# A change to a kernel

A Trainium2 kernel in Tile. Each change is traced through the code before it is run; then its result is given, and at the end why.

## The inputs

From the reference program:

~~~python
D_MODEL = 1024
BATCH = 1
SEQ = 512
DEPTH = 1
GRID_W = 64
CTX_LEN = 256
EPS = 1e-6
N_MOD = 6
SGU_WIDTH = 1024
SGU_CHUNK = 128
SGU_GROUPS = 8
SGU_GROUP_DIM = SGU_WIDTH // SGU_GROUPS
GLA_HEADS = 4
GLA_KEY_DIM = D_MODEL // 2
GLA_VAL_DIM = D_MODEL
GLA_HEAD_K = GLA_KEY_DIM // GLA_HEADS
GLA_HEAD_V = GLA_VAL_DIM // GLA_HEADS
GLA_RANK = 16
GLA_GATE_NORMALIZER = 16.0
GLA_CHUNK = 64
D_FF = 2816
CONV_K = 3
IN_SPLITS = (SGU_WIDTH, SGU_WIDTH, GLA_KEY_DIM, GLA_VAL_DIM, D_MODEL, D_MODEL, GLA_KEY_DIM, GLA_VAL_DIM, 2 * GLA_RANK)
D_IN = sum(IN_SPLITS)
OFF_KVG = sum(IN_SPLITS[:6])
kernel_name = "hybrid_sgu_gla_convglu_prefix_dit"
_drawn_inputs = setup_inputs
def setup_inputs(seed: int = 0) -> dict:
    key = jax.random.key(seed)
    ks = jax.random.split(key, 32)
    def nrm(k, shape, scale):
        return jax.random.normal(k, shape, jnp.float32) * scale
    def gain(k, shape):
        return 1.0 + nrm(k, shape, 0.1)
    D = D_MODEL
    return {
        "x": nrm(ks[0], (BATCH, SEQ, D), 1.0),
        "c": nrm(ks[1], (BATCH, D), 1.0),
        "ctx": nrm(ks[2], (BATCH, CTX_LEN, D), 1.0),
        "c_ctx": nrm(ks[3], (D,), 1.0),
        "w_ada": nrm(ks[4], (DEPTH, D, N_MOD * D), 0.5 * D ** -0.5),
        "b_ada": nrm(ks[5], (DEPTH, N_MOD * D), 0.01),
        "norm1_g": gain(ks[6], (DEPTH, D)),
        "norm2_g": gain(ks[7], (DEPTH, D)),
        "w_in": nrm(ks[8], (DEPTH, D, D_IN), D ** -0.5),
        "sgu_ln_g": gain(ks[9], (DEPTH, SGU_WIDTH)),
        "sgu_ln_b": nrm(ks[10], (DEPTH, SGU_WIDTH), 0.01),
        "sgu_w": nrm(ks[11], (DEPTH, SGU_GROUPS, SGU_CHUNK, SGU_CHUNK), 0.5 * SGU_CHUNK ** -0.5),
        "sgu_b": gain(ks[12], (DEPTH, SGU_GROUPS, SGU_CHUNK)),
        "gla_w2": nrm(ks[13], (DEPTH, 2, GLA_RANK, GLA_KEY_DIM), GLA_RANK ** -0.5),
        "gla_b2": nrm(ks[14], (DEPTH, 2, GLA_KEY_DIM), 0.1),
        "gla_norm_g": gain(ks[15], (DEPTH, GLA_VAL_DIM)),
        "w_br_a": nrm(ks[16], (DEPTH, SGU_WIDTH, D), SGU_WIDTH ** -0.5),
        "w_br_b": nrm(ks[17], (DEPTH, GLA_VAL_DIM, D), GLA_VAL_DIM ** -0.5),
        "w_o": nrm(ks[18], (DEPTH, D, D), D ** -0.5),
        "ffn_w_up": nrm(ks[19], (DEPTH, D, 2 * D_FF), D ** -0.5),
        "ffn_conv_w": nrm(ks[20], (DEPTH, CONV_K, CONV_K, D_FF), 1.0 / CONV_K),
        "ffn_conv_b": nrm(ks[21], (DEPTH, D_FF), 0.01),
        "ffn_w_down": nrm(ks[22], (DEPTH, D_FF, D), D_FF ** -0.5),
        "final_norm_g": gain(ks[23], (D,)),
    }
def setup_inputs(seed=0):
    import zlib
    import numpy as np
    out = dict(_drawn_inputs(seed))
    spreads = {}
    factors = {'ctx': 4.032,
     'c_ctx': 6.136,
     'b_ada': 5.034,
     'sgu_ln_g': 8.0,
     'sgu_ln_b': 64.0,
     'sgu_b': 4.652,
     'gla_w2': 2.708,
     'gla_b2': 8.0,
     'gla_norm_g': 5.028,
     'ffn_conv_b': 31.983}
    for name, (base, spread) in spreads.items():
        noise = np.random.default_rng([zlib.crc32(name.encode()), seed]).standard_normal(out[name].shape)
        drawn = base * np.exp(spread * noise) if base else spread * noise
        out[name] = __import__('jax').numpy.asarray(drawn.astype(out[name].dtype))
    for name, factor in factors.items():
        out[name] = (out[name] * factor).astype(out[name].dtype)
    return out
~~~

## The kernel

This version passes the check below. Parts that the changes do not touch are left out, as marked.

~~~python
from contextlib import ExitStack
import concourse.bass as bass
import concourse.tile as tile
from concourse import mybir
from concourse.masks import make_identity
from concourse._compat import with_exitstack
F32 = mybir.dt.float32
F32R = mybir.dt.float32r
BF16 = mybir.dt.bfloat16
U32 = mybir.dt.uint32
AF = mybir.ActivationFunctionType
ALU = mybir.AluOpType
AX = mybir.AxisListType
P = 128
D = 1024
S = 512
LC = 256
KT = 8
NH = 4
FF = 2816
FT = 22
GW = 64
EPS = 1e-6
O_U, O_VS, O_Q, O_R, O_GA, O_GB, O_K, O_V, O_LR = 0, 1024, 2048, 2560, 3584, 4608, 5632, 6144, 7168
HEAP = 44
LATE = 27
AHEAD = 3
@with_exitstack
def backbone_kernel(
    stack: ExitStack,
    tc: tile.TileContext,
    x, c, ctx, c_ctx, w_ada, b_ada, norm1_g, norm2_g, w_in, sgu_ln_g, sgu_ln_b, sgu_w, sgu_b,
    gla_w2, gla_b2, gla_norm_g, w_br_a, w_br_b, w_o, ffn_w_up, ffn_conv_w, ffn_conv_b,
    ffn_w_down, final_norm_g, out,
):
    nc = tc.nc
    V, A, G, T = nc.vector, nc.scalar, nc.gpsimd, nc.tensor
    cp = stack.enter_context(tc.tile_pool(name="cp", bufs=1))
    wp = stack.enter_context(tc.tile_pool(name="wp", bufs=5))
    hp = stack.enter_context(tc.tile_pool(name="hp", bufs=HEAP))
    lp = stack.enter_context(tc.tile_pool(name="lp", bufs=LATE))
    sp = stack.enter_context(tc.tile_pool(name="sp", bufs=8))
    pm = stack.enter_context(tc.tile_pool(name="pm", bufs=4, space=bass.MemoryType.PSUM))
    pg = stack.enter_context(tc.tile_pool(name="pg", bufs=4, space=bass.MemoryType.PSUM))
    cnt = [0]
    def nm(s):
        cnt[0] += 1
        return f"{s}_{cnt[0]}"
    def heap(shape, dt=F32, s="h"):
        return hp.tile(shape, dt, tag="h", name=nm(s))
    def late(shape, dt=F32, s="l"):
        return lp.tile(shape, dt, tag="l", name=nm(s))
    def small(n, s="s"):
        return sp.tile([P, n], F32, tag=f"sm{n}", name=nm(s))
    def mm():
        return pm.tile([P, 512], F32, tag="mm", name=nm("mm"))
    def gl():
        return pg.tile([P, 512], F32, tag="gl", name=nm("gl"))
    def const(shape, s, dt=F32):
        return cp.tile(shape, dt, tag=s, name=s)
    dma = nc.sync.dma_start
    ident = const([P, P], "ident")
    make_identity(nc, ident)
    ones = const([P, P], "ones")
    G.memset(ones, 1.0)
    maskf = const([P, P], "maskf")
    G.affine_select(out=maskf, in_=ones, pattern=[[1, P]], base=0, channel_multiplier=-1,
                    compare_op=ALU.is_ge, fill=0.0)
    maskb = const([P, P], "maskb")
    G.affine_select(out=maskb, in_=ones, pattern=[[-1, P]], base=0, channel_multiplier=1,
                    compare_op=ALU.is_ge, fill=0.0)
    eps_t = const([P, 1], "eps_t")
    G.memset(eps_t, EPS)
    one_t = const([P, 1], "one_t")
    G.memset(one_t, 1.0)
    masks = (maskf.bitcast(U32), maskb.bitcast(U32))
    r8 = lambda ap: ap.rearrange("(a p) -> a p", p=P)
    adma = nc.scalar.dma_start
    A.preload_act_table_set("natural_log_exp_and_others")
    rows_a = late([72, P], s="rows")
    for o, ap in ((0, c[0]), (8, c_ctx), (16, norm1_g[0]), (24, b_ada[0])):
        adma(rows_a[o:o + ap.shape[0] // P, :], r8(ap))
    def tok_load(ap, n, pool):
        tiles = []
        for t in range(n):
            pair = [pool([P, 512], s="xin") for _ in range(2)]
            for hf in range(2):
                dma(pair[hf], ap[t * P:(t + 1) * P, hf * 512:(hf + 1) * 512])
            tiles.append(pair)
        return tiles
    xin = tok_load(x[0], 4, heap)
    specs = []
    def w_cols(w, c0, n=P, k0=0, kn=KT):
        specs.append((w[k0 * P:(k0 + kn) * P, c0:c0 + n].rearrange("(k p) c -> p k c", p=P), kn, n))
    wi = w_in[0]
    FIRST = [(O_LR, 32), (O_K, P), (O_Q, P), (O_K + P, P), (O_Q + P, P)]
    for h in range(NH):
        if h >= 2:
            w_cols(wi, O_K + h * P)
            w_cols(wi, O_Q + h * P)
        w_cols(wi, O_V + h * 256, 256, 0, 4)
        w_cols(wi, O_V + h * 256, 256, 4, 4)
    for q in range(4):
        w_cols(wi, O_VS + q * 256, 256, 0, 4)
        w_cols(wi, O_VS + q * 256, 256, 4, 4)
    for j in range(KT):
        w_cols(wi, O_U + j * P)
    for j in range(KT):
        w_cols(wi, O_GA + j * P)
        w_cols(w_br_a[0], j * P)
    for j in range(KT):
        w_cols(wi, O_R + j * P)
    for j in range(KT):
        w_cols(wi, O_GB + j * P)
        w_cols(w_br_b[0], j * P)
    for q in range(4):
        w_cols(w_o[0], q * 256, 256, 0, 4)
        w_cols(w_o[0], q * 256, 256, 4, 4)
    for f in range(FT):
        w_cols(ffn_w_up[0], f * P)
        w_cols(ffn_w_up[0], FF + f * P)
    for half in range(2):
        for k in range(FT // 2):
            w_cols(ffn_w_down[0], half * 512, 512, 2 * k, 2)
    raws, splits = {}, {}
    pos = [0, 0, 0]
    def stream_load(upto):
        while pos[0] < min(upto, len(specs)):
            i = pos[0]
            ap, kn, n = specs[i]
            raw = wp.tile([P, kn, n], F32, tag="raw", name=nm("raw"), bufs=4)
            dma(raw, ap)
            raws[i] = raw
            pos[0] += 1
    def stream_split(upto):
        while pos[1] < min(upto, len(specs)):
            i = pos[1]
            stream_load(i + 1)
            _, kn, n = specs[i]
            raw = raws.pop(i)
            wh = wp.tile([P, kn, n], F32R, tag="wh", name=nm("wh"))
            wl = wp.tile([P, kn, n], F32R, tag="wl", name=nm("wl"))
            A.copy(wh, raw)
            V.tensor_tensor(wl, raw, wh.bitcast(F32), op=ALU.subtract)
            splits[i] = (wh, wl)
            pos[1] += 1
    def weights():
        i = pos[2]
        pos[2] += 1
        stream_split(i + 2)
        stream_load(i + 1 + AHEAD)
        return splits.pop(i)
    NG = 4
    KG = KT // NG
    CG = KG * P
    fw = []
    for i, (c0, n) in enumerate(FIRST):
        wn = 96 if n == 32 else n
        raw = const([P, KT, n], "raw0") if i == 0 else wp.tile([P, KT, n], F32, tag="raw", name=nm("raw"), bufs=4)
        fw.append((raw, wp.tile([P, KT, wn], F32R, tag="wh", name=nm("wh")),
                   wp.tile([P, KT, wn], F32R, tag="wl", name=nm("wl"))))
    def ada_load(g):
        wa = []
        for kp in range(4):
            for kind in range(2):
                t_ = late([P, 2, CG], s="wa")
                c0 = kind * D + g * CG
                dma(t_, w_ada[0, kp * 256:(kp + 1) * 256, c0:c0 + CG].rearrange("(k p) c -> p k c", p=P))
                wa.append(t_)
        return wa
    def first_load(g):
        for (raw, _, _), (c0, n) in zip(fw, FIRST):
            dma(raw[:, g * KG:(g + 1) * KG, :],
                wi[g * CG:(g + 1) * CG, c0:c0 + n].rearrange("(k p) c -> p k c", p=P))
    was = {0: ada_load(0)}
    first_load(0)
    was[1] = ada_load(1)
    first_load(1)
    rows_b = late([40, P], s="rows")
    for o, ap in ((0, norm2_g[0]), (8, sgu_ln_g[0]), (16, sgu_ln_b[0]), (24, gla_norm_g[0])):
        G.dma_start(rows_b[o:o + 8, :], r8(ap))
    G.dma_start(rows_b[32:40, :], gla_b2[0].rearrange("d (h p) -> (d h) p", p=P))
    w2r = []
    for d in range(2):
        raw = late([96, 512], s="w2r")
        G.memset(raw, 0.0)
        for m in range(3):
            G.dma_start(raw[32 * m + 16 * d:32 * m + 16 * d + 16, :], gla_w2[0, d])
        w2r.append(raw)
    bg = []
    def tick(n=1):
        for _ in range(n):
            while bg:
                try:
                    next(bg[0])
                    break
                except StopIteration:
                    bg.pop(0)
    def drain():
        while bg:
            tick()
    def split_act(src, n=512, s="a", lo_pool=heap):
        hi = heap([P, n], F32R, s=s + "h")
        lo = lo_pool([P, n], F32R, s=s + "l")
        V.tensor_copy(hi, src)
        V.tensor_tensor(lo, src, hi.bitcast(F32), op=ALU.subtract)
        return hi, lo
    def prod_cm(ps, w, acts, c0=0, n=512):
        wh, wl = w
        for k in range(KT):
            ah, al = acts[k]
            for i, (a, b) in enumerate(((wh, ah), (wh, al), (wl, ah))):
                T.matmul(ps, a[:, k, :], b[:, c0:c0 + n], start=(k == 0 and i == 0),
                         stop=(k == KT - 1 and i == 2))
    def prod_tm(ps, w2, acts, t):
        for k in range(KT):
            wh, wl = w2[k // 4]
            ah, al = acts[k]
            for i, (a, b) in enumerate(((ah, wh), (ah, wl), (al, wh))):
                T.matmul(ps, a[:, t * P:(t + 1) * P], b[:, k % 4, :], start=(k == 0 and i == 0),
                         stop=(k == KT - 1 and i == 2))
    def rstd_of(ss, n, dim):
        r = small(n, "rstd")
        A.activation(r, ss, AF.Sqrt, bias=eps_t, scale=1.0 / dim)
        V.reciprocal(r, r)
        return r
    def columns(rows, n, name):
        ps = mm()
        T.transpose(ps[:, :n], rows, ident[:n, :n])
        cols_ = const([P, n], name)
        V.tensor_copy(cols_, ps[:, :n])
        return cols_
    vec_a = columns(rows_a, 72, "vec_a")
    cT, n1g, bada = vec_a[:, 0:16], vec_a[:, 16:24], vec_a[:, 24:72]
    warm = mm()
    for i in range(10):
        T.matmul(warm[:, :256], ones, ident.unsqueeze(1).to_broadcast([P, 2, P]), start=True, stop=True)
    wsb = small(1, "warm")
    V.tensor_copy(wsb, warm[:, 0:1])
    sg = small(16, "sg")
    A.activation(sg, cT, AF.Exp, scale=-1.0)
    V.tensor_scalar(sg, sg, 1.0, None, op0=ALU.add)
    V.reciprocal(sg, sg)
    cs = const([P, KT, 32], "cs")
    V.memset(cs, 0.0)
    V.tensor_tensor(cs[:, :, 0], cT[:, 0:8], sg[:, 0:8], op=ALU.mult)
    V.tensor_tensor(cs[:, :, 1], cT[:, 8:16], sg[:, 8:16], op=ALU.mult)
    def rstd_ln(ss, n, dim):
        v, r, t_ = small(n, "v"), small(n, "r"), small(n, "t")
        V.tensor_scalar(v, ss, 1.0 / dim, EPS, op0=ALU.mult, op1=ALU.add)
        A.activation(r, v, AF.Ln)
        A.activation(r, r, AF.Exp, scale=-0.5)
        V.tensor_tensor(t_, r, r, op=ALU.mult)
        V.scalar_tensor_tensor(t_, t_, -0.5, v, op0=ALU.mult, op1=ALU.mult)
        V.scalar_tensor_tensor(r, t_, 1.5, r, op0=ALU.add, op1=ALU.mult)
        return r
    def norm_in(tiles, n):
        ss = small(2 * n, "ss")
        for t in range(n):
            for hf in range(2):
                junk = heap([P, 512], BF16, s="junk")
                ia = A.activation(junk, tiles[t][hf], AF.Square, accum_out=ss[:, hf * n + t:hf * n + t + 1])
        V.tensor_tensor(ss[:, 0:n], ss[:, 0:n], ss[:, n:2 * n], op=ALU.add)
        rs = rstd_ln(ss[:, 0:n], n, D)
        for hf in range(2):
            for t in range(n):
                if t % 3 == 2:
                    A.mul(tiles[t][hf], tiles[t][hf], rs[:, t:t + 1])
                else:
                    iv = V.tensor_scalar(tiles[t][hf], tiles[t][hf], rs[:, t:t + 1], None, op0=ALU.mult)
        return ia, iv
    ia, iv = norm_in(xin, 4)
    selm = const([P, 4], "selm")
    for i in range(4):
        V.tensor_tensor(selm[:, i:i + 1], ident[:, 32 * (i // 2) + i % 2:32 * (i // 2) + i % 2 + 1],
                        ident[:, 64 + 32 * (i // 2) + i % 2:64 + 32 * (i // 2) + i % 2 + 1], op=ALU.add)
    bsc1 = const([P, 8], "bsc1")
    V.tensor_scalar(bsc1, bada[:, 8:16], 1.0, None, op0=ALU.add)
    am, bm_ = const([P, KT, 2], "am"), const([P, KT, 2], "bm")
    def first_split(g):
        ks = slice(g * KG, (g + 1) * KG)
        for raw, wh, wl in fw:
            if raw.shape[2] == 32:
                for m in range(3):
                    cm = slice(32 * m, 32 * m + 32)
                    A.copy(wh[:, ks, cm], raw[:, ks, :])
                    V.tensor_tensor(wl[:, ks, cm], raw[:, ks, :], wh[:, ks, cm].bitcast(F32), op=ALU.subtract)
            else:
                A.copy(wh[:, ks, :], raw[:, ks, :])
                V.tensor_tensor(wl[:, ks, :], raw[:, ks, :], wh[:, ks, :].bitcast(F32), op=ALU.subtract)
    hx, hc = [], []
    def ada_group(g, wa):
        xps = []
        for k in range(g * KG, (g + 1) * KG):
            ps = (mm, gl)[g > 0]()
            for t in range(4):
                T.transpose(ps[:, t * P:(t + 1) * P], xin[t][k // 4][:, (k % 4) * P:(k % 4 + 1) * P], ident)
            xps.append(ps)
        aps = gl()
        for kp in range(4):
            for kk in range(2):
                for kind in range(2):
                    j = kind + 2 * kk
                    T.matmul(aps[32 * j:32 * j + 32, :CG], cs[:, 2 * kp + kk, :], wa[2 * kp + kind][:, kk, :],
                             start=(kp == 0), stop=(kp == 3), tile_position=(0, 32 * j))
        asb = heap([P, CG], s="asb")
        V.tensor_copy(asb, aps[:, :CG])
        sel = gl()
        for b in range(KG):
            T.matmul(sel[:, b * 4:b * 4 + 4], asb[:, b * P:(b + 1) * P], selm, start=True, stop=True)
        sv = sel[:, :4 * KG].rearrange("p (b k r) -> p b k r", b=KG, k=2)
        ks = slice(g * KG, (g + 1) * KG)
        V.tensor_tensor(am[:, ks, :], sv[:, :, 1, :], bsc1[:, ks].unsqueeze(2).to_broadcast([P, KG, 2]), op=ALU.add)
        V.tensor_tensor(am[:, ks, :], am[:, ks, :], n1g[:, ks].unsqueeze(2).to_broadcast([P, KG, 2]), op=ALU.mult)
        V.tensor_tensor(bm_[:, ks, :], sv[:, :, 0, :], bada[:, ks].unsqueeze(2).to_broadcast([P, KG, 2]), op=ALU.add)
        for k in range(g * KG, (g + 1) * KG):
            f = heap([P, S], s="hf")
            A.activation(f, xps[k % KG], AF.Identity, bias=bm_[:, k, 0:1], scale=am[:, k, 0:1])
            hx.append(split_act(f, S, "hx"))
    def ctx_turn(k2):
        ps = gl()
        for kk in range(2):
            k = 2 * k2 + kk
            for t in range(2):
                o = kk * 256 + t * P
                T.transpose(ps[:, o:o + P], cin[t][k // 4][:, (k % 4) * P:(k % 4 + 1) * P], ident)
        f = heap([P, 2, LC], s="hcf")
        hi = heap([P, 2, LC], F32R, s="hch")
        lo = heap([P, 2, LC], F32R, s="hcl")
        for kk in range(2):
            k = 2 * k2 + kk
            A.activation(f[:, kk, :], ps[:, kk * 256:(kk + 1) * 256], AF.Identity, bias=bm_[:, k, 1:2],
                         scale=am[:, k, 1:2])
            hc.append((hi[:, kk, :], lo[:, kk, :]))
        V.tensor_copy(hi, f)
        V.tensor_tensor(lo, f, hi.bitcast(F32), op=ALU.subtract)
    with tc.issue_after(ia.ins), tc.issue_after(iv.ins):
        first_split(0)
    ada_group(0, was.pop(0))
    fps = [mm(), mm(), mm(), mm(), gl()]
    for g in range(NG):
        if g + 2 < NG:
            was[g + 2] = ada_load(g + 2)
            first_load(g + 2)
        if g == 1:
            cin = tok_load(ctx[0], 2, late)
        if g == 2:
            norm_in(cin, 2)
        if g + 1 < NG:
            first_split(g + 1)
        for i, (raw, wh, wl) in enumerate(fw):
            if i == 3 and g + 1 < NG:
                ada_group(g + 1, was.pop(g + 1))
            if i >= 1 and g == NG - 1:
                ctx_turn(i - 1)
            n = wh.shape[2]
            for k in range(g * KG, (g + 1) * KG):
                ah, al = hx[k]
                for z, (a, b) in enumerate(((wh, ah), (wh, al), (wl, ah))):
                    T.matmul(fps[i][:n, :], a[:, k, :], b, start=(k == 0 and z == 0), stop=(k == KT - 1 and z == 2))
    vec_b = columns(rows_b, 40, "vec_b")
    n2g, lng, lnb, gng, b2 = (vec_b[:, 8 * i:8 * i + 8] for i in range(5))
    def lr_stack(dst, ps):
        V.tensor_copy(dst, ps)
        V.tensor_tensor(dst[64:96, :], ps[64:96, :], dst[64:96, :].bitcast(F32), op=ALU.subtract)
    w2s = []
    for d in range(2):
        raw = w2r[d]
        st = late([96, 512], F32R, s="w2s")
        V.tensor_copy(st, raw)
        V.tensor_tensor(st[32:64, :], raw[32:64, :], st[32:64, :].bitcast(F32), op=ALU.subtract)
        w2s.append(st)
    pmask = []
    for d in range(2):
        t_ = late([P, 4, P], s="pmask")
        G.memset(t_, 0.0)
        pmask.append(t_)
    lrx = heap([96, S], F32R, s="lrx")
    lrc = heap([96, LC], F32R, s="lrc")
    tc.keep_in_program_order(A.preload_act_table_set("natural_log_exp_and_others"))
    lr_stack(lrx, fps[0][:96, :])
    QS = float(P) ** -0.5
    kxs, qxs = {}, {}
    for i, (store, h) in enumerate(((kxs, 0), (qxs, 0), (kxs, 1), (qxs, 1))):
        t_ = heap([P, S], s="kq")
        if store is qxs:
            A.mul(t_, fps[i + 1], QS)
        else:
            V.tensor_copy(t_, fps[i + 1])
        store[h] = t_
    o_tok = []
    oss = const([P, NH, 4], "oss")
    heads = [dict() for _ in range(NH)]
    def gate_col(h):
        return ([b2[:, d * 4 + h:d * 4 + h + 1] for d in range(2)],
                [w2s[d][:, h * P:(h + 1) * P] for d in range(2)])
    def step_zc(h):
        S_ = heads[h]
        bcol, wz = gate_col(h)
        zc = gl()
        for d in range(2):
            T.matmul(zc[:, d * LC:(d + 1) * LC], wz[d], lrc, start=True, stop=True)
        l = heap([P, 2, LC], s="lc")
        m = heap([P, 2, LC], s="mc")
        for d in range(2):
            zd = zc[:, d * LC:(d + 1) * LC]
            A.activation(l[:, d, :], zd, AF.Abs, bias=bcol[d])
            V.tensor_scalar(m[:, d, :], zd, bcol[d], 0.0, op0=ALU.add, op1=ALU.min)
        A.activation(l, l, AF.Exp, scale=-1.0)
        A.activation(l, l, AF.Ln, bias=one_t)
        for d in range(2):
            suf = heap([P, LC + 1], s="suf")
            if d == 0:
                V.memset(suf[:, LC:LC + 1], 0.0)
                V.tensor_tensor_scan(suf[:, LC - 1::-1], m[:, 0, ::-1], l[:, 0, ::-1], 0.0, op0=ALU.add,
                                     op1=ALU.subtract)
                e_in = suf[:, 1:LC + 1]
            else:
                V.memset(suf[:, 0:1], 0.0)
                V.tensor_tensor_scan(suf[:, 1:LC + 1], m[:, 1, :], l[:, 1, :], 0.0, op0=ALU.add, op1=ALU.subtract)
                e_in = suf[:, 0:LC]
            A.activation(l[:, d, :], e_in, AF.Exp, scale=1.0 / 16)
        S_["ec"] = l
    def step_zx(h):
        S_ = heads[h]
        bcol, wz = gate_col(h)
        zx = []
        for d in range(2):
            z = gl()
            T.matmul(z, wz[d], lrx, start=True, stop=True)
            zx.append(z)
        lx, mx = [], []
        for d in range(2):
            l_ = heap([P, 4, P], s="lx")
            A.activation(l_, zx[d], AF.Abs, bias=bcol[d])
            m_ = heap([P, 4, P], s="mx")
            V.tensor_scalar(m_, zx[d], bcol[d], 0.0, op0=ALU.add, op1=ALU.min)
            lx.append(l_)
            mx.append(m_)
        for t_ in lx:
            A.activation(t_, t_, AF.Exp, scale=-1.0)
        for t_ in lx:
            A.activation(t_, t_, AF.Ln, bias=one_t)
        S_["dec"], S_["eq"], S_["ek"] = [], [], []
        for d in range(2):
            bc = heap([P, 4, P], s="bc")
            for i in range(4):
                r = slice(None, None, 1 if d == 0 else -1)
                V.tensor_tensor_scan(bc[:, i, r], mx[d][:, i, r], lx[d][:, i, r], 0.0, op0=ALU.add, op1=ALU.subtract)
            mid, last = (63, 127) if d == 0 else (64, 0)
            bmid, blast = bc[:, :, mid], bc[:, :, last]
            dec = small(4, "dec")
            V.tensor_tensor(dec, blast, bmid, op=ALU.subtract)
            if d == 0:
                V.tensor_tensor(dec[:, 0:3], dec[:, 0:3], bc[:, 1:4, mid], op=ALU.add)
                V.tensor_copy(dec[:, 3:4], bc[:, 0, mid:mid + 1])
            else:
                V.tensor_tensor(dec[:, 1:4], dec[:, 1:4], bc[:, 0:3, mid], op=ALU.add)
                V.tensor_copy(dec[:, 0:1], bc[:, 3, mid:mid + 1])
            V.tensor_tensor(mx[d], bc, bmid.unsqueeze(2).to_broadcast([P, 4, P]), op=ALU.subtract)
            A.activation(dec, dec, AF.Exp, scale=1.0 / 16)
            A.activation(lx[d], mx[d], AF.Exp, scale=1.0 / 16)
            A.activation(bc, mx[d], AF.Exp, scale=-1.0 / 16)
            S_["dec"].append(dec)
            S_["eq"].append(lx[d])
            S_["ek"].append(bc)
    def step_decay(h, kx, qx, kc):
        S_ = heads[h]
        v4 = lambda ap: ap.rearrange("p (i t) -> p i t", i=4)
        S_["q"], S_["k"] = [], []
        for d in range(2):
            V.tensor_tensor(S_["ek"][d], v4(kx), S_["ek"][d], op=ALU.mult)
            V.tensor_tensor(S_["eq"][d], v4(qx), S_["eq"][d], op=ALU.mult)
            S_["k"].append(S_["ek"][d])
            S_["q"].append(S_["eq"][d])
        V.tensor_tensor(S_["ec"], S_["ec"], kc.unsqueeze(1).to_broadcast([P, 2, LC]), op=ALU.mult)
    def step_transpose(h):
        S_ = heads[h]
        tp = gl()
        for d in range(2):
            for t in range(2):
# ... lines 482 to 493 left out
    def step_scores(h):
        S_ = heads[h]
        for d in range(2):
            sc = gl()
            for i in range(4):
                T.matmul(sc[:, i * P:(i + 1) * P], S_["k"][d][:, i, :], S_["q"][d][:, i, :], start=True, stop=True)
            V.copy_predicated(pmask[d], masks[d].unsqueeze(1).to_broadcast([P, 4, P]),
                              sc.rearrange("p (i t) -> p i t", i=4))
        pt = heap([P, 4, P], s="pt")
        V.tensor_tensor(pt, pmask[0], pmask[1], op=ALU.add)
        S_["pt"] = pt
    def step_s0(h):
        S_ = heads[h]
        S_["st"] = []
        for d in range(2):
            s0 = gl()
            for t in range(2):
                T.matmul(s0[:, :256], S_["kcT"][:, 2 * d + t, :], S_["vc"][:, t, :], start=(t == 0), stop=(t == 1))
            st = [heap([P, 2, 256], s="st"), heap([P, 2, 256], s="st")]
            S_["st"].append([st[i // 2][:, i % 2, :] for i in range(4)])
            f = 3 if d == 0 else 0
            A.activation(S_["st"][d][0 if d == 0 else 3], s0[:, :256], AF.Copy, scale=S_["dec"][d][:, f:f + 1])
    def step_u(h):
        S_ = heads[h]
        for n in range(3):
            for d in range(2):
                i, j = (n, n + 1) if d == 0 else (3 - n, 2 - n)
                u = gl()
                T.matmul(u[:, :256], S_["kT"][d][:, i, :], S_["vx"][i // 2][:, i % 2, :], start=True, stop=True)
                tmp = heap([P, 256], s="stt")
                V.tensor_tensor(tmp, u[:, :256], S_["st"][d][i], op=ALU.add)
                V.tensor_scalar(S_["st"][d][j], tmp, S_["dec"][d][:, i:i + 1], None, op0=ALU.mult)
    def step_o(h, part):
        S_ = heads[h]
# ... lines 528 to 542 left out
    def hook():
        if hooks:
            f = hooks.pop(0)
            f[0](*f[1:])
    kcs = {}
    def ctx_k(h, w):
        ps = mm()
        prod_cm(ps[:, :LC], w, hc, 0, LC)
        kcs[h] = heap([P, LC], s="kc")
        A.copy(kcs[h], ps[:, :LC])
    step_zx(0)
    ps = mm()
# ... lines 555 to 602 left out
    def sgu_turn(i):
        ps = gl()
        for g in range(4):
            T.transpose(ps[:, g * P:(g + 1) * P], sw[i][:, g, :], ident)
        V.tensor_copy(swT[i], ps)
    def sgu_bias(i):
        ps = gl()
        T.matmul(ps, ones, swT[i], start=True, stop=True)
        for g in range(4):
            V.scalar_tensor_tensor(sgb[i][:, g, :], ps[:, g * P:(g + 1) * P],
                                   lnb[:, 4 * i + g:4 * i + g + 1], sgb[i][:, g, :], op0=ALU.mult, op1=ALU.add)
# ... lines 614 to 617 left out
    def vs_view(q, t):
        return vraw[q][t // 2][:, t % 2, :]
    for q in range(4):
        w2 = (weights(), weights())
        vraw.append([late([P, 2, 256], s="vr") for _ in range(2)])
# ... lines 623 to 634 left out
    A.activation(var, var, AF.Sqrt, bias=eps_t, scale=1.0)
# ... lines 636 to 643 left out
    def o_scale(h):
        for t in range(4):
            ov = o_tok[h][t // 2][:, t % 2, :]
            V.tensor_scalar(ov, ov, ors[:, h, t:t + 1], None, op0=ALU.mult)
    def o_turn(h):
        for hv in range(2):
            ps = gl()
            for t in range(4):
                T.transpose(ps[:, t * P:(t + 1) * P], o_tok[h][t // 2][:, t % 2, hv * P:(hv + 1) * P], ident)
            t_ = late([P, S], s="ot")
            j = 2 * h + hv
            A.mul(t_, ps, gng[:, j:j + 1])
            o_t.append(t_)
    bc_g = {}
    cols = {}
    def ada2():
        for part in range(2):
# ... lines 661 to 696 left out
    def sgu_part(j, ug):
        ps = gl()
        for t in range(4):
            T.matmul(ps[:, t * P:(t + 1) * P], vsn[j][:, t, :], swT[j // 4][:, j % 4, :], start=True, stop=True)
        s_ = heap([P, 4, P], s="sg")
        V.scalar_tensor_tensor(s_, ps.rearrange("p (t r) -> p t r", t=4), lng[:, j:j + 1],
                               sgb[j // 4][:, j % 4, :].unsqueeze(1).to_broadcast([P, 4, P]), op0=ALU.mult, op1=ALU.add)
        V.tensor_tensor(ug, s_.rearrange("p t r -> p (t r)"), ug, op=ALU.mult)
        a_act.append(split_act(ug, s="a"))
# ... lines 706 to 708 left out
        ps = mm()
# ... lines 710 to 724 left out
        ps = mm()
# ... lines 726 to 730 left out
        ps = mm()
        prod_cm(ps, w, a_act)
        V.tensor_tensor(sga, ps, sga, op=ALU.mult)
        t1.append(sga)
        tick(2)
    for j in range(KT):
        w = weights()
        ps = mm()
# ... lines 739 to 741 left out
        V.tensor_tensor(sr, o_t[j], sr, op=ALU.mult)
        V.tensor_tensor(sr, ps, sr, op=ALU.mult)
        ob.append(split_act(sr, s="ob"))
        tick(2)
    mg = []
    for j in range(KT):
        w = weights()
        ps = mm()
        prod_cm(ps, w, hx)
        sgb_ = heap([P, S], s="sgb")
        A.activation(sgb_, ps, AF.Sigmoid)
        tick(2)
        w = weights()
        ps = mm()
        prod_cm(ps, w, ob)
        V.tensor_tensor(sgb_, ps, sgb_, op=ALU.mult)
        V.tensor_tensor(sgb_, sgb_, t1[j], op=ALU.add)
        mg.append(split_act(sgb_, s="mg", lo_pool=late))
        tick(2)
    drain()
    am2 = const([P, 8], "am2")
    V.tensor_scalar(am2, cols["sc"], 1.0, None, op0=ALU.add)
    V.tensor_tensor(am2, am2, n2g, op=ALU.mult)
    bm2 = cols["sh"]
    x1 = []
    for t in range(4):
        row = []
        for hf in range(2):
            t_ = late([P, 512], s="x1")
            dma(t_, x[0, t * P:(t + 1) * P, hf * 512:(hf + 1) * 512])
            row.append(t_)
        x1.append(row)
    crow = [late([110, P], s="crow") for _ in range(2)]
    cw = ffn_conv_w[0].rearrange("a b (f p) -> (a b f) p", p=P)
    dma(crow[0], cw[0:110])
    dma(crow[1][0:88, :], cw[110:198])
    dma(crow[1][88:110, :], r8(ffn_conv_b[0]))
    ccol = const([P, 220], "ccol")
    for i in range(2):
        ps = gl()
        T.transpose(ps[:, :110], crow[i], ident[:110, :110])
        V.tensor_copy(ccol[:, i * 110:(i + 1) * 110], ps[:, :110])
    ss2 = const([P, 4, 4], "ss2")
    h2 = [(heap([P, S], F32R, s="h2h"), heap([P, S], F32R, s="h2l")) for _ in range(KT)]
    def norm2_tok(t):
        s_ = small(1, "n2s")
        V.reduce_sum(s_, ss2[:, t, :], axis=AX.X)
        r = rstd_of(s_, 1, D)
        xs = [heap([P, 512], s="xs") for _ in range(2)]
        for hf in range(2):
            V.tensor_scalar(xs[hf], x1[t][hf], r, None, op0=ALU.mult)
        return xs
    xs_t = []
    def norm2_half(hf):
        for k2 in range(4):
            ps = gl()
            for kk in range(2):
                k = 2 * k2 + kk
                for tt in range(2):
                    o = kk * 256 + tt * P
                    T.transpose(ps[:, o:o + P], xs_t[2 * hf + tt][k // 4][:, (k % 4) * P:(k % 4 + 1) * P], ident)
            f = heap([P, 512], s="h2f")
            for kk in range(2):
                k = 2 * k2 + kk
                fk = f[:, kk * 256:(kk + 1) * 256]
                A.activation(fk, ps[:, kk * 256:(kk + 1) * 256], AF.Identity, bias=bm2[:, k:k + 1],
                             scale=am2[:, k:k + 1])
                hh, hl = (z[:, hf * 256:(hf + 1) * 256] for z in h2[k])
                V.tensor_copy(hh, fk)
                V.tensor_tensor(hl, fk, hh.bitcast(F32), op=ALU.subtract)
    for q in range(4):
        w2 = (weights(), weights())
        for t in range(4):
            ps = mm()
            prod_tm(ps[:, :256], w2, mg, t)
            xv = x1[t][q // 2][:, (q % 2) * 256:(q % 2) * 256 + 256]
            gv = bc_g["g1", q // 2][:, (q % 2) * 256:(q % 2) * 256 + 256]
            tmp = late([P, 256], s="yt")
            V.tensor_tensor(tmp, ps[:, :256], gv, op=ALU.mult)
            V.tensor_tensor(xv, xv, tmp, op=ALU.add)
            A.activation(tmp, xv, AF.Square, accum_out=ss2[:, t, q:q + 1])
            if q == 3:
                xs_t.append(norm2_tok(t))
                if t % 2 == 1:
                    norm2_half(t // 2)
    gact = []
    def conv_part(f, pa, pv):
        wcol = lambda tap: ccol[:, tap * FT + f:tap * FT + f + 1]
        a_ = heap([P, 8, GW], s="ca")
        A.copy(a_, pa)
        acc = heap([P, 8, GW], s="cacc")
        A.activation(acc, pa, AF.Identity, bias=ccol[:, 198 + f:199 + f], scale=wcol(4))
        for tap in (0, 1, 2, 3, 5, 6, 7, 8):
            dy, dx = tap // 3 - 1, tap % 3 - 1
            r0, r1 = max(0, -dy), 8 - max(0, dy)
            c0, c1 = max(0, -dx), GW - max(0, dx)
            o = acc[:, r0:r1, c0:c1]
            V.scalar_tensor_tensor(o, a_[:, r0 + dy:r1 + dy, c0 + dx:c1 + dx], wcol(tap), o, op0=ALU.mult, op1=ALU.add)
        A.activation(acc, acc, AF.Gelu)
        V.tensor_tensor(acc, acc, pv.rearrange("p (r w) -> p r w", w=GW), op=ALU.mult)
        gact.append(acc)
    for f in range(0, 2):
        pass
    ws = [weights() for _ in range(4)]
    pss = [mm() for _ in range(4)]
    for hf in range(2):
        for i in range(4):
            prod_cm(pss[i][:, hf * 256:(hf + 1) * 256], ws[i], h2, hf * 256, 256)
    conv_part(0, pss[0], pss[1])
    conv_part(1, pss[2], pss[3])
    for f in range(2, FT):
        pa = mm()
        prod_cm(pa, weights(), h2)
        pv = mm()
        prod_cm(pv, weights(), h2)
        conv_part(f, pa, pv)
    fng = []
    for hf in range(2):
        t_ = late([P, 512], s="fng")
        dma(t_, final_norm_g[hf * 512:(hf + 1) * 512].unsqueeze(0).to_broadcast([P, 512]))
        fng.append(t_)
    gs = []
    ss3 = const([P, 4, 2], "ss3")
    def down(ps, g, w, kk, t, first, last):
        gh, gl_ = g
        wh, wl = w
        for i, (a, b) in enumerate(((gh, wh), (gh, wl), (gl_, wh))):
            T.matmul(ps, a[:, t * P:(t + 1) * P], b[:, kk, :], start=(first and i == 0), stop=(last and i == 2))
    for hf in range(2):
        pss = [(mm, gl)[hf]() for _ in range(4)]
        for kc_ in range(8):
            w = weights()
            for kk in range(2):
                k = 2 * kc_ + kk
                if hf == 0:
                    gs.append(split_act(gact[k].rearrange("p r w -> p (r w)"), s="g"))
                for t in range(4):
                    down(pss[t], gs[k], w, kk, t, k == 0, False)
        wl3 = [weights() for _ in range(3)]
        if hf == 0:
            for k in range(16, 22):
                gs.append(split_act(gact[k].rearrange("p r w -> p (r w)"), s="g"))
        for t in range(4):
            for k in range(16, 22):
                down(pss[t], gs[k], wl3[(k - 16) // 2], k % 2, t, False, k == 21)
            tmp = late([P, 512], s="yt")
            V.tensor_tensor(tmp, pss[t], bc_g["g2", hf], op=ALU.mult)
            V.tensor_tensor(x1[t][hf], x1[t][hf], tmp, op=ALU.add)
            A.activation(tmp, x1[t][hf], AF.Square, accum_out=ss3[:, t, hf:hf + 1])
            if hf == 1:
                s_ = small(1, "n3s")
                V.tensor_tensor(s_, ss3[:, t, 0:1], ss3[:, t, 1:2], op=ALU.add)
                r = rstd_of(s_, 1, D)
                for z in range(2):
                    V.scalar_tensor_tensor(x1[t][z], x1[t][z], r, fng[z], op0=ALU.mult, op1=ALU.mult)
                    dma(out[0, t * P:(t + 1) * P, z * 512:(z + 1) * 512], x1[t][z])
_INS = ['x', 'c', 'ctx', 'c_ctx', 'w_ada', 'b_ada', 'norm1_g', 'norm2_g', 'w_in', 'sgu_ln_g', 'sgu_ln_b', 'sgu_w',
        'sgu_b', 'gla_w2', 'gla_b2', 'gla_norm_g', 'w_br_a', 'w_br_b', 'w_o', 'ffn_w_up', 'ffn_conv_w', 'ffn_conv_b',
        'ffn_w_down', 'final_norm_g']
_OUTS = [((1, 512, 1024), 'float32')]
def kernel(**inputs):
    import numpy as _np
    import concourse.bacc as _bacc
    import concourse.tile as _tile
    from concourse import mybir as _mybir
    from concourse.bass_utils import run_bass_kernel_spmd as _run
    nc = _bacc.Bacc("TRN2", target_bir_lowering=False, num_devices=1)
    arrays, args = {}, []
    for name in _INS:
        a = _np.ascontiguousarray(inputs[name])
        arrays[f"in_{name}_dram"] = a
        args.append(nc.dram_tensor(f"in_{name}_dram", a.shape, _mybir.dt.from_np(a.dtype), kind="ExternalInput").ap())
    for i, (shape, dtype) in enumerate(_OUTS):
        dt = _mybir.dt.from_np(_np.dtype(dtype))
        args.append(nc.dram_tensor(f"out_{i}_dram", shape, dt, kind="ExternalOutput").ap())
    with _tile.TileContext(nc) as tc:
        backbone_kernel(tc, *args)
    r = _run(nc, [arrays], core_ids=[0])
    got = tuple(r.results[0][f"out_{i}_dram"] for i in range(len(_OUTS)))
    return got[0]
~~~

## The check

Each version is built for the chip and then run in the instruction-level simulator with its race detector on. The run must end, and the outputs must be finite and agree with the reference within bounds. A version can fail by a data race, a semaphore race, a deadlock, NaN or inf, wrong values, a read of memory that it has not written, or a refusal by the build. The simulator fills memory that was never written with NaN and refuses most reads of bytes that still belong to an earlier tile. Tile gives a tile its slot at its first write; tiles of one tag take their slots in the order in which the code first writes them, while other ready work may be reordered; a deadlock over slots is found when the kernel is built. The race detector takes semaphore waits and drains, with what follows from them, as order. Queue order serves between TensorE's matmuls and transposes, except in the row-tile case below; on another engine it does not order a compute instruction's write after an earlier compute instruction's read, whatever the distance. It also counts as data races, when nothing orders them, two engines on one PSUM bank and 32-partition quadrant, reads included; two matmuls from different row tiles of one tiling mode into one bank and quadrant; and two Pool instructions in which different Q7 cores both read or both write the same 16 partitions, the cores being counted from each operand's start partition. A wait on an engine's compute instruction covers its earlier compute instructions. Most reads of SBUF or PSUM bytes last written under another tensor's name are refused, padding included.

## Change 1, to the kernel above

~~~diff
--- before.py
+++ after.py
@@ -150,9 +150,9 @@
         stream_split(i + 2)
         stream_load(i + 1 + AHEAD)
         return splits.pop(i)
-    NG = 4
-    KG = KT // NG
-    CG = KG * P
+    GROUPS = (1, 1, 2, 2, 1, 1)
+    NG = len(GROUPS)
+    G0 = [sum(GROUPS[:i]) for i in range(NG)]
     fw = []
     for i, (c0, n) in enumerate(FIRST):
         wn = 96 if n == 32 else n
@@ -161,20 +161,23 @@
                    wp.tile([P, KT, wn], F32R, tag="wl", name=nm("wl"))))
     def ada_load(g):
         wa = []
-        for kp in range(4):
+        cg = GROUPS[g] * P
+        nk = 512 // cg
+        for kp in range(KT // nk):
             for kind in range(2):
-                t_ = late([P, 2, CG], s="wa")
-                c0 = kind * D + g * CG
-                dma(t_, w_ada[0, kp * 256:(kp + 1) * 256, c0:c0 + CG].rearrange("(k p) c -> p k c", p=P))
+                t_ = late([P, nk, cg], s="wa")
+                c0 = kind * D + G0[g] * P
+                dma(t_, w_ada[0, kp * nk * P:(kp + 1) * nk * P, c0:c0 + cg].rearrange("(k p) c -> p k c", p=P))
                 wa.append(t_)
         return wa
     def first_load(g):
         for (raw, _, _), (c0, n) in zip(fw, FIRST):
-            dma(raw[:, g * KG:(g + 1) * KG, :],
-                wi[g * CG:(g + 1) * CG, c0:c0 + n].rearrange("(k p) c -> p k c", p=P))
+            dma(raw[:, 2 * g:2 * g + 2, :],
+                wi[2 * g * P:(2 * g + 2) * P, c0:c0 + n].rearrange("(k p) c -> p k c", p=P))
     was = {0: ada_load(0)}
     first_load(0)
     was[1] = ada_load(1)
+    was[2] = ada_load(2)
     first_load(1)
     rows_b = late([40, P], s="rows")
     for o, ap in ((0, norm2_g[0]), (8, sgu_ln_g[0]), (16, sgu_ln_b[0]), (24, gla_norm_g[0])):
@@ -224,8 +227,8 @@
         A.activation(r, ss, AF.Sqrt, bias=eps_t, scale=1.0 / dim)
         V.reciprocal(r, r)
         return r
-    def columns(rows, n, name):
-        ps = mm()
+    def columns(rows, n, name, bank=mm):
+        ps = bank()
         T.transpose(ps[:, :n], rows, ident[:n, :n])
         cols_ = const([P, n], name)
         V.tensor_copy(cols_, ps[:, :n])
@@ -278,7 +281,7 @@
     V.tensor_scalar(bsc1, bada[:, 8:16], 1.0, None, op0=ALU.add)
     am, bm_ = const([P, KT, 2], "am"), const([P, KT, 2], "bm")
     def first_split(g):
-        ks = slice(g * KG, (g + 1) * KG)
+        ks = slice(2 * g, 2 * g + 2)
         for raw, wh, wl in fw:
             if raw.shape[2] == 32:
                 for m in range(3):
@@ -290,32 +293,37 @@
                 V.tensor_tensor(wl[:, ks, :], raw[:, ks, :], wh[:, ks, :].bitcast(F32), op=ALU.subtract)
     hx, hc = [], []
     def ada_group(g, wa):
+        ng = GROUPS[g]
+        k0, cg = G0[g], ng * P
+        nk = 512 // cg
         xps = []
-        for k in range(g * KG, (g + 1) * KG):
+        for k in range(k0, k0 + ng):
             ps = (mm, gl)[g > 0]()
             for t in range(4):
                 T.transpose(ps[:, t * P:(t + 1) * P], xin[t][k // 4][:, (k % 4) * P:(k % 4 + 1) * P], ident)
             xps.append(ps)
         aps = gl()
-        for kp in range(4):
-            for kk in range(2):
-                for kind in range(2):
-                    j = kind + 2 * kk
-                    T.matmul(aps[32 * j:32 * j + 32, :CG], cs[:, 2 * kp + kk, :], wa[2 * kp + kind][:, kk, :],
-                             start=(kp == 0), stop=(kp == 3), tile_position=(0, 32 * j))
-        asb = heap([P, CG], s="asb")
-        V.tensor_copy(asb, aps[:, :CG])
+        for k in range(KT):
+            for kind in range(2):
+                j = kind + 2 * (k % 2)
+                T.matmul(aps[32 * j:32 * j + 32, :cg], cs[:, k, :], wa[2 * (k // nk) + kind][:, k % nk, :],
+                         start=(k < 2), stop=(k >= KT - 2), tile_position=(0, 32 * j))
+        asb = heap([P, cg], s="asb")
+        ia = V.tensor_copy(asb, aps[:, :cg])
+        if g == 0:
+            with tc.issue_after(ia.ins):
+                first_split(0)
         sel = gl()
-        for b in range(KG):
+        for b in range(ng):
             T.matmul(sel[:, b * 4:b * 4 + 4], asb[:, b * P:(b + 1) * P], selm, start=True, stop=True)
-        sv = sel[:, :4 * KG].rearrange("p (b k r) -> p b k r", b=KG, k=2)
-        ks = slice(g * KG, (g + 1) * KG)
-        V.tensor_tensor(am[:, ks, :], sv[:, :, 1, :], bsc1[:, ks].unsqueeze(2).to_broadcast([P, KG, 2]), op=ALU.add)
-        V.tensor_tensor(am[:, ks, :], am[:, ks, :], n1g[:, ks].unsqueeze(2).to_broadcast([P, KG, 2]), op=ALU.mult)
-        V.tensor_tensor(bm_[:, ks, :], sv[:, :, 0, :], bada[:, ks].unsqueeze(2).to_broadcast([P, KG, 2]), op=ALU.add)
-        for k in range(g * KG, (g + 1) * KG):
+        sv = sel[:, :4 * ng].rearrange("p (b k r) -> p b k r", b=ng, k=2)
+        ks = slice(k0, k0 + ng)
+        V.tensor_tensor(am[:, ks, :], sv[:, :, 1, :], bsc1[:, ks].unsqueeze(2).to_broadcast([P, ng, 2]), op=ALU.add)
+        V.tensor_tensor(am[:, ks, :], am[:, ks, :], n1g[:, ks].unsqueeze(2).to_broadcast([P, ng, 2]), op=ALU.mult)
+        V.tensor_tensor(bm_[:, ks, :], sv[:, :, 0, :], bada[:, ks].unsqueeze(2).to_broadcast([P, ng, 2]), op=ALU.add)
+        for k in range(k0, k0 + ng):
             f = heap([P, S], s="hf")
-            A.activation(f, xps[k % KG], AF.Identity, bias=bm_[:, k, 0:1], scale=am[:, k, 0:1])
+            A.activation(f, xps[k - k0], AF.Identity, bias=bm_[:, k, 0:1], scale=am[:, k, 0:1])
             hx.append(split_act(f, S, "hx"))
     def ctx_turn(k2):
         ps = gl()
@@ -334,31 +342,32 @@
             hc.append((hi[:, kk, :], lo[:, kk, :]))
         V.tensor_copy(hi, f)
         V.tensor_tensor(lo, f, hi.bitcast(F32), op=ALU.subtract)
-    with tc.issue_after(ia.ins), tc.issue_after(iv.ins):
-        first_split(0)
     ada_group(0, was.pop(0))
     fps = [mm(), mm(), mm(), mm(), gl()]
     for g in range(NG):
-        if g + 2 < NG:
-            was[g + 2] = ada_load(g + 2)
-            first_load(g + 2)
-        if g == 1:
+        k0, ng = G0[g], GROUPS[g]
+        if g + 3 < NG:
+            was[g + 3] = ada_load(g + 3)
+            if g < 2:
+                first_load(g + 2)
+        if g == 2:
             cin = tok_load(ctx[0], 2, late)
-        if g == 2:
+        if g == 3:
             norm_in(cin, 2)
-        if g + 1 < NG:
-            first_split(g + 1)
+        if g in (1, 2, 3):
+            first_split(g)
         for i, (raw, wh, wl) in enumerate(fw):
-            if i == 3 and g + 1 < NG:
+            if i == (1 if ng == 1 else 3) and g + 1 < NG:
                 ada_group(g + 1, was.pop(g + 1))
             if i >= 1 and g == NG - 1:
                 ctx_turn(i - 1)
             n = wh.shape[2]
-            for k in range(g * KG, (g + 1) * KG):
+            for k in range(k0, k0 + ng):
                 ah, al = hx[k]
                 for z, (a, b) in enumerate(((wh, ah), (wh, al), (wl, ah))):
                     T.matmul(fps[i][:n, :], a[:, k, :], b, start=(k == 0 and z == 0), stop=(k == KT - 1 and z == 2))
-    vec_b = columns(rows_b, 40, "vec_b")
+        if g == 3:
+            vec_b = columns(rows_b, 40, "vec_b", gl)
     n2g, lng, lnb, gng, b2 = (vec_b[:, 8 * i:8 * i + 8] for i in range(5))
     def lr_stack(dst, ps):
         V.tensor_copy(dst, ps)
@@ -861,40 +870,56 @@
         dma(t_, final_norm_g[hf * 512:(hf + 1) * 512].unsqueeze(0).to_broadcast([P, 512]))
         fng.append(t_)
     gs = []
-    ss3 = const([P, 4, 2], "ss3")
-    def down(ps, g, w, kk, t, first, last):
+    ss3 = const([P, 4, 3], "ss3")
+    xg = []
+    def down(ps, g, w, kk, t, c0, n, first, last):
         gh, gl_ = g
         wh, wl = w
         for i, (a, b) in enumerate(((gh, wh), (gh, wl), (gl_, wh))):
-            T.matmul(ps, a[:, t * P:(t + 1) * P], b[:, kk, :], start=(first and i == 0), stop=(last and i == 2))
+            T.matmul(ps, a[:, t * P:(t + 1) * P], b[:, kk, c0:c0 + n], start=(first and i == 0),
+                     stop=(last and i == 2))
+    TAIL = 6
+    def out_step(pv, hf, t, c0, n, part):
+        tmp = late([P, n], s="yt")
+        xv = x1[t][hf][:, c0:c0 + n]
+        V.tensor_tensor(tmp, pv, bc_g["g2", hf][:, c0:c0 + n], op=ALU.mult)
+        V.tensor_tensor(xv, xv, tmp, op=ALU.add)
+        A.activation(tmp, xv, AF.Square, accum_out=ss3[:, t, part:part + 1])
+    V.memset(ss3, 0.0)
     for hf in range(2):
-        pss = [(mm, gl)[hf]() for _ in range(4)]
-        for kc_ in range(8):
+        if hf == 0:
+            pss = [[(mm(), 0, 512)] for _ in range(4)]
+        else:
+            pss = [[(gl(), 0, 512)] for _ in range(3)] + [[(gl(), 0, 256), (mm(), 256, 256)]]
+        for kc_ in range((FT - TAIL) // 2):
             w = weights()
             for kk in range(2):
                 k = 2 * kc_ + kk
                 if hf == 0:
                     gs.append(split_act(gact[k].rearrange("p r w -> p (r w)"), s="g"))
                 for t in range(4):
-                    down(pss[t], gs[k], w, kk, t, k == 0, False)
-        wl3 = [weights() for _ in range(3)]
+                    for ps, c0, n in pss[t]:
+                        down(ps[:, :n], gs[k], w, kk, t, c0, n, k == 0, False)
+        wl3 = [weights() for _ in range(TAIL // 2)]
         if hf == 0:
-            for k in range(16, 22):
-                gs.append(split_act(gact[k].rearrange("p r w -> p (r w)"), s="g"))
+            for k in range(FT - TAIL, FT):
+                gs.append(split_act(gact[k].rearrange("p r w -> p (r w)"), s="g", lo_pool=late))
         for t in range(4):
-            for k in range(16, 22):
-                down(pss[t], gs[k], wl3[(k - 16) // 2], k % 2, t, False, k == 21)
-            tmp = late([P, 512], s="yt")
-            V.tensor_tensor(tmp, pss[t], bc_g["g2", hf], op=ALU.mult)
-            V.tensor_tensor(x1[t][hf], x1[t][hf], tmp, op=ALU.add)
-            A.activation(tmp, x1[t][hf], AF.Square, accum_out=ss3[:, t, hf:hf + 1])
-            if hf == 1:
+            for i, (ps, c0, n) in enumerate(pss[t]):
+                for k in range(FT - TAIL, FT):
+                    down(ps[:, :n], gs[k], wl3[(k - FT + TAIL) // 2], k % 2, t, c0, n, False, k == FT - 1)
+                out_step(ps[:, :n], hf, t, c0, n, hf + i)
+            if hf == 0:
+                xg.append(late([P, 512], s="xg"))
+                V.tensor_tensor(xg[t], x1[t][0], fng[0], op=ALU.mult)
+            else:
                 s_ = small(1, "n3s")
-                V.tensor_tensor(s_, ss3[:, t, 0:1], ss3[:, t, 1:2], op=ALU.add)
+                V.reduce_sum(s_, ss3[:, t, :], axis=AX.X)
                 r = rstd_of(s_, 1, D)
-                for z in range(2):
-                    V.scalar_tensor_tensor(x1[t][z], x1[t][z], r, fng[z], op0=ALU.mult, op1=ALU.mult)
-                    dma(out[0, t * P:(t + 1) * P, z * 512:(z + 1) * 512], x1[t][z])
+                A.mul(xg[t], xg[t], r)
+                adma(out[0, t * P:(t + 1) * P, 0:512], xg[t])
+                V.scalar_tensor_tensor(x1[t][1], x1[t][1], r, fng[1], op0=ALU.mult, op1=ALU.mult)
+                dma(out[0, t * P:(t + 1) * P, 512:1024], x1[t][1])
 _INS = ['x', 'c', 'ctx', 'c_ctx', 'w_ada', 'b_ada', 'norm1_g', 'norm2_g', 'w_in', 'sgu_ln_g', 'sgu_ln_b', 'sgu_w',
         'sgu_b', 'gla_w2', 'gla_b2', 'gla_norm_g', 'w_br_a', 'w_br_b', 'w_o', 'ffn_w_up', 'ffn_conv_w', 'ffn_conv_b',
         'ffn_w_down', 'final_norm_g']
~~~

### Trace

1. The hunks in order.
   - `GROUPS = (1, 1, 2, 2, 1, 1)` gives NG = 6 and G0 = [0, 1, 2, 4, 6, 7].
   - `ada_load` shapes its "l" tiles by group; `first_load` is fixed to two k rows per call; `was[2]` is loaded earlier.
   - `columns` takes a `bank` argument.
   - `first_split` uses `2 * g`, and `first_split(0)` moves into `ada_group(0)` under `issue_after`.
   - `ada_group` has new k ranges, `wa` indices, start and stop flags.
   - The g loop shifts the loads, splits and cin, and puts `vec_b` at g == 3 in a "gl" bank.
   - The tail has `ss3` [P,4,3], a new tag-"l" tile `xg`, one output tile split over a gl and an mm bank, six lo parts in the late pool, and an `adma` store.

2. `ada_load` shapes. For one k column, cg = 128 and nk = 4: two kp by two kinds give four tiles [P,4,128], 2048 bytes each. For two, cg = 256 and nk = 2: eight tiles [P,2,256], also 2048 bytes. Rows `kp * nk * P` to `(kp + 1) * nk * P` cover 0 to 1023 both ways. List order is kp outer, kind inner, so `wa[2 * (k // nk) + kind][:, k % nk, :]` names row block k. For k = 5, nk = 4: wa[2+kind], index 1, row block 5. Correct.

3. Accumulation in `aps`. j = kind + 2*(k%2). Strips 0 and 1 start at k = 0 and stop at k = 6; strips 2 and 3 start at k = 1 and stop at k = 7, matching `start=(k < 2)`, `stop=(k >= KT - 2)`. Each strip is a column tile on its own 32 partitions of one bank, all with row tile 0. The Trainium skill (PSUM) scopes `first_mm` clearing to bank and written quadrants, so one strip's start leaves the others' bits alone. `selm` still adds the even and odd strips. All 128 rows of `asb` come from written strips.

4. Are weights split before use? Split 0 covers k 0,1; `if g in (1, 2, 3): first_split(g)` covers 2g and 2g+1.
   - g = 0 uses k = 0 and g = 1 uses k = 1, both from split 0.
   - g = 2 uses 2,3, split at g = 1. g = 3 uses 4,5, split at g = 2. g = 4,5 use 6,7, split at g = 3.
   - Loads: 0 and 1 before the loop, 2 at g = 0, 3 at g = 1, all before their split.
   - `hx` for group g+1 is appended during loop g, so `hx[k]` exists. At g = 5, `am` and `bm_` are complete for `ctx_turn`, and cin was normed at g = 3.

5. Does `issue_after` close a cycle? `asb`'s copy needs the aps matmuls, hence `cs` and `wa`, and nothing from `first_split`. The split's V instructions follow that copy; its A copies need only DMA data. Outside the split itself, the first reader of wh is the fps matmul, later in code. `ia` is local to `ada_group`. No cycle.

6. "gl" banks, four slots. First writes: aps0, sel0, x1, aps1, sel1, then fps[4] at g = 0, i = 4. Once fps[4] is held, three slots remain. Group 2 writes two xps and aps, and sel needs a fourth. aps is released by the copy to `asb`, which precedes sel and depends on nothing in sel. sel takes that slot; the xps then go through A. Groups 3, 4 and 5 need no more. `vec_b`'s bank is released by its copy. "mm" has vec_a, warm, one xps, then four fps, each earlier one with a reader that does not need fps. It closes.

7. "l" slots in the prologue, 27. Cumulative first writes: rows_a 1, ada0 5, ada1 9, ada2 17, rows_b 18, w2r 20, ada3 28, ada4 32, ada5 36, cin 40. The 28th needs rows_a released, by the vec_a transpose. Writes 29 to 32 need ada0 gone, 33 to 36 ada1, 37 to 40 part of ada2. Could a sync-queue stall hold back what frees them? Group 2's matmuls run in loop g = 1 and need fps rows k = 0,1, loaded by `first_load(0)`, ahead of the stalled transfers. No cycle.

8. "h" slots in the tail, 44. The old code ended at k = 21 with 42 gs tiles, one gact and the new hi, making 44, and lo as a 45th. That passes because ready hf = 1 matmuls could use gs[0] early in free gl banks and release it. The change removes that escape: strip t = 3 now needs an mm bank, held until hf = 0's t = 0 is read. Does it deadlock? The last six lo tiles use `lo_pool=late`. Up to k = 15 the live count peaks at 30 + 7 + 2 = 39. After that, hi adds one and gact frees one, so the peak is 39. No early release is needed.

9. "l" slots in the tail. x1 takes 8, fng 2, lo 6, xg 4: 20. `bc_g` is made in `ada2`, whose lines are partly left out; if it sits in this pool, its two g2 tiles make 22, and even all four make 24. Three slots remain for `yt`, each released after its Square. The mg lo tiles and crow are already dead, and so is rows_b. It closes on the printed tiles.

10. PSUM in the tail. At hf = 1, three gl tiles of 512, one gl of 256 and one mm of 256. The mm tile's first write waits for `out_step` of hf = 0, t = 0, whose inputs are earlier matmuls and do not need hf = 1. Each tile has its own bank, so each k == 0 start clears only its own group. `b[:, kk, c0:c0 + n]` with c0 = 256 stays in the 512-wide weight. Weights: 8 + 3 per half, against 11 specs. `wl3` plus one split ahead is four of five wh slots.

11. `ss3`. Part is hf + i: 0 for the first half, 1 for the second, and 2 only for t = 3, i = 1. For t = 0 to 2 column 2 is read by `reduce_sum`; who wrote it? `V.memset(ss3, 0.0)`, before the first accumulate. The sums are thus complete, and `rstd_of(s_, 1, D)` is unchanged in meaning.

12. Output. `xg[t]` is written from the finished `x1[t][0]` times fng[0], then `A.mul` by r, a [P,1] SBUF scale, then stored at columns 0:512. x1[t][1] is scaled by r and fng[1] in place and stored at 512:1024. The A-queue store reads what A wrote; the Trainium skill (VectorE page) says queue order is no data fence, but these are Tile tiles, whose accesses are tracked and get their semaphores. The two stores write disjoint DRAM.

13. Space: `ss3` grows from 32 to 48 bytes, and slot counts are unchanged; this is small.

14. No fault was found. The riskiest new access is the split output tile, whose mm bank removes an early release of gs slots; `lo_pool=late` closes it with 39 of 44 heap slots. The residual risk is in slot pressure from lines left out. The forecast is a pass.

Verdict before the run: it passes the check (chance of passing: 87 in 100).

### Result

The version passed the check.

## Why change 1 passed

A near version deadlocked:

~~~text
DeadlockException: Deadlock detected!
Tile gl_1363_7970 (needed by I-7972, InstTensorTensor from kernel.py::209) is waiting for a slot of tag 'h' of pool 'hp' (bufs=44); all of that tag's slots are held by cacc_1280_7605, gh_1290_7633, gh_1292_7649, gh_1297_7671, gh_1299_7687, gh_1304_7709, gh_1306_7725, gh_1311_7747, gh_1313_7763, gh_1318_7785, gh_1320_7801, gh_1325_7823, gh_1327_7839, gh_1332_7861, gh_1334_7877, gh_1339_7899, gh_1341_7915, gh_1352_7949, gh_1354_7953, gh_1356_7957, gh_1358_7961, gh_1360_7965, gh_1362_7969, gl_1291_7634, gl_1293_7650, gl_1298_7672, gl_1300_7688, gl_1305_7710, gl_1307_7726, gl_1312_7748, gl_1314_77 [cut]
[cut]
~~~

From that version to this one:

~~~diff
--- before.py
+++ after.py
@@ -904,5 +904,5 @@
         if hf == 0:
             for k in range(FT - TAIL, FT):
-                gs.append(split_act(gact[k].rearrange("p r w -> p (r w)"), s="g"))
+                gs.append(split_act(gact[k].rearrange("p r w -> p (r w)"), s="g", lo_pool=late))
         for t in range(4):
             for i, (ps, c0, n) in enumerate(pss[t]):
~~~

The weak point is the heap, `HEAP = 44`. While `split_act` handles block k in the first `down` half, the live tiles are 22 − k of `gact`, 2k finished parts and 2 new ones: 24 + k. For k = 21 with both parts in `hp` that is 45.

The near version's message shows this: `gl_1363_7970` waits while one `cacc` tile and 22 `gh` tiles are printed as held. The list is cut; 21 `gl` tiles would complete the 44.

Early release of `gs[0]` needs every hf = 1 matmul on it. One of them now writes `(mm(), 256, 256)`, and all four mm banks are held by hf = 0 sums that need the missing lo part. That wait is likely the rest of the cycle; the message does not print it.

With `lo_pool=late` on the last six blocks, the heap peaks at 24 + 15 = 39 for k = 15. It stays there, since each later hi is followed by one `gact` release. The deciding rule, slots per tag, comes from the code and the message.

On a chip. No chip run of this version is shown, and a pass in the simulator leaves that open.

The trace in hindsight. Step 8 decided it and reached the real cause: 42 parts, one `gact` and a hi make 44, lo is the 45th, and the bank `(mm(), 256, 256)` blocks early release. Its peak of 39 recounts correctly. Step 10 gives the bank wait that step 8 relies on.

Step 9's total rests partly on `ada2`, whose lines are left out, and on a guess about the pool of `bc_g`; the pass settles that the late pool had room for six more tiles in this build. The pass also settles the doubts of steps 5, 6 and 7 about cycles in the prologue for this build.

To carry over. When a change moves one output tile of a later pass into a bank pool that the earlier pass still holds, recount the heap at its fullest without counting on the later pass to release tiles early, and move parts to another pool if the count exceeds its slots.
